# A change to a kernel

A Trainium2 kernel in raw Bass. Each change is traced through the code before it is run; then its result is given, and at the end why.

## The inputs

From the reference program:

~~~python
D_MODEL = 1024
BATCH = 1
SEQ = 512
DEPTH = 2
DEC_BATCH = 8
DEC_SEQ = 1
PAST_LEN = 2048
PAGE_SIZE = 128
N_EVEN = (DEPTH + 1) // 2
N_ODD = DEPTH // 2
D_FF = ((8 * D_MODEL // 3 + 127) // 128) * 128
RMS_EPS = 1e-6
ROPE_THETA = 10000.0
CHUNK = 128
Q_BLOCK = 128
RET_HEADS = 4
RET_DK = D_MODEL // 8
RET_DV = D_MODEL // 4
SSM_HEADS = 16
SSM_HEAD_DIM = 64
SSM_D_INNER = SSM_HEADS * SSM_HEAD_DIM
SSM_STATE = 64
SSM_GROUPS = 2
CONV_W = 4
CONV_DIM = SSM_D_INNER + 2 * SSM_GROUPS * SSM_STATE
HYB_IN = 2 * RET_HEADS * RET_DK + 2 * RET_HEADS * RET_DV + SSM_D_INNER + CONV_DIM + SSM_HEADS
HYB_MIX = RET_HEADS * RET_DV + SSM_D_INNER
MLA_HEADS = 16
Q_LORA = 512
KV_LORA = 256
QK_NOPE = 64
QK_ROPE = 32
V_DIM = 64
MLA_IN = Q_LORA + KV_LORA + QK_ROPE
MLA_SCALE = (QK_NOPE + QK_ROPE) ** -0.5
kernel_name = 'hybrid_retention_ssd_mla_macaron_step'
~~~

The reference program's inputs, by name, type and shape:

~~~text
x_prompt: float32 [1, 512, 1024]
x_sample: float32 [8, 1, 1024]
state_ret: float32 [1, 8, 4, 128, 256]
state_ssm: float32 [1, 8, 16, 64, 64]
state_conv: float32 [1, 8, 3, 1280]
cache_ckv: float32 [1, 160, 128, 256]
cache_krope: float32 [1, 160, 128, 32]
page_table: int32 [8, 16]
norm_ffn1: float32 [2, 1024]
ffn1_w_in: float32 [2, 1024, 5632]
ffn1_w_out: float32 [2, 2816, 1024]
norm_mix: float32 [2, 1024]
norm_ffn2: float32 [2, 1024]
ffn2_w_in: float32 [2, 1024, 5632]
ffn2_w_out: float32 [2, 2816, 1024]
hyb_w_in: float32 [1, 1024, 5392]
hyb_w_out: float32 [1, 2048, 1024]
hyb_conv_w: float32 [1, 4, 1280]
hyb_conv_b: float32 [1, 1280]
hyb_dt_bias: float32 [1, 16]
hyb_a_log: float32 [1, 16]
hyb_d_skip: float32 [1, 16]
hyb_norm_w: float32 [1, 1024]
mla_w_in: float32 [1, 1024, 800]
mla_q_norm_w: float32 [1, 512]
mla_kv_norm_w: float32 [1, 256]
mla_w_uq: float32 [1, 512, 1536]
mla_w_uk: float32 [1, 256, 16, 64]
mla_w_uv: float32 [1, 256, 16, 64]
mla_w_o: float32 [1, 1024, 1024]
final_norm_w: float32 [1024]
~~~

## The kernel

This version passes the check below. Parts that the changes do not touch are left out, as marked.

~~~python
import numpy as np
import concourse.bass as bass
from concourse import mybir
from contextlib import ExitStack
F32 = mybir.dt.float32
F32R = mybir.dt.float32r
I32 = mybir.dt.int32
ALU = mybir.AluOpType
ACT = mybir.ActivationFunctionType
AX = mybir.AxisListType
P = 128
D = 1024
KD = D // P
NP_ = 512
NS = 8
T = NP_ + NS
TH = T // 2
TQ = T // 4
NTT = NP_ // P
FF = 2816
KF = FF // P
# ... lines 22 to 26 left out
SH, SHD = 16, 64
CONV_W = 4
XBC = 10
MH, NOPE, ROPE, VD = 16, 64, 32, 64
QL, KVL = 512, 256
MLA_SCALE = (NOPE + ROPE) ** -0.5
NEG = -1e30
R = 4
CW = 4 * P
BLOB = 2 * KVL + ROPE
# ... lines 37 to 47 left out
        self.first, self.count = {}, {}
        self.chunks = []
        self.order = []
    def step(self, name, chunks=0, unused=0):
        s = self.n % 2
        self.set_of[name], self.turn_of[name] = s, self.turns[s]
        self.turns[s] += 1
        self.n += 1
        self.first[name], self.count[name] = len(self.chunks), chunks + unused
        for c in range(chunks):
            self.chunks.append((name, c == chunks - 1, True))
        for c in range(unused):
            self.chunks.append((name, False, False))
        self.order.append(name)
# ... lines 62 to 69 left out
    plan = Plan()
# ... lines 71 to 95 left out
    for g, after in enumerate(("ssm xT0", "ssm xT1", "ssm prep")):
# ... lines 97 to 140 left out
def mla_steps(plan):
# ... lines 142 to 145 left out
    plan.step("mla cnorm")
    for g in range(8):
        plan.step(("uq", g), 2)
# ... lines 149 to 165 stand in the diff
    plan = make_plan(phases)
    NCH = len(plan.chunks)
    BASE = 16512
    cursor = [BASE]
    def at(name, shape, offset, dtype=F32):
        return nc.alloc_sbuf_tensor_at(name, shape, dtype, offset=offset)
# ... lines 172 to 175 left out
    XT, _ = sb("residual", [P, KD, T])
    XH, XH_OFF = sb("x_high", [P, KD, T], F32R)
    XL, XL_OFF = sb("x_low", [P, KD, T], F32R)
    WRAW, _ = sb("w_raw", [P, R, CW])
    WH, WH_OFF = sb("w_high", [P, R, CW], F32R)
    WL, _ = sb("w_low", [P, R, CW], F32R)
    RSTD, RSTD_OFF = sb("rstd", [P, T])
# ... lines 183 to 188 left out
    HT, HT_OFF = sb("hidden", [P, 2, T])
    PV, _ = sb("vectors", [P, V_COLS])
    CON, _ = sb("constants", [P, 5, P])
    REGION = cursor[0]
    IDENT, ONES, UPTO, AFTER, NEGM = (CON[:, i, :] for i in range(5))
    HH = at("hidden_high", [P, KF, T], REGION, F32R)
    HL = at("hidden_low", [P, KF, T], REGION + KF * T * 4, F32R)
    PS = nc.alloc_psum_tensor("psum", [P, 8, 512], F32)
    stack = ExitStack()
    sem = lambda name: stack.enter_context(nc.semaphore(name))
    w_loaded = [sem(f"w_loaded{i}") for i in range(R)]
    w_high = sem("w_high_done")
    w_split = sem("w_split_done")
    w_used = sem("w_used")
# ... lines 203 to 215 left out
    def bank0(step):
        return 4 * plan.set_of[step]
    def acc(step, banks=4):
# ... lines 219 to 221 left out
    def wait_full(eng, step, i=None):
        n = plan.turn_of[step] + 1
        eng.wait_ge(acc_full[plan.set_of[step]], n if i is None else n + i)
    def wait_free(eng, step, i=None):
        n = plan.turn_of[step] + 1
        eng.wait_ge(acc_free[plan.set_of[step]], n if i is None else n + i)
    def acquire(pe, step, i=None):
        n = plan.turn_of[step]
        if n:
            pe.wait_ge(acc_free[plan.set_of[step]], n if i is None else n + i)
# ... lines 232 to 241 left out
    def slot_free(eng, n, i=None, used=0, split=0):
        if n < R:
            return
        step, last, real = plan.chunks[n - R]
        if not real:
            eng.wait_ge(w_split, n - R + 1 if i is None else split * i + (n - R + 1))
        elif last:
            wait_full(eng, step, i)
        else:
            k = plan.used_through(n - R)
            eng.wait_ge(w_used, k if i is None else used * i + k)
    def split_high(act, n, i=None, used=0, split=0, per_slot=0):
# ... lines 254 to 257 left out
        nc.scalar.activation(WH[:, slot, :], WRAW[:, slot, :], ACT.Copy).then_inc(w_high, 1)
    def split_low(dve, n, i=None, per=0):
        slot = n % R
        dve.wait_ge(w_high, n + 1 if i is None else per * i + (n + 1))
        nc.vector.tensor_tensor(WL[:, slot, :], WRAW[:, slot, :], WH[:, slot, :].bitcast(F32),
                                ALU.subtract).then_inc(w_split, 1)
    def gemm(pe, step, mtiles, ktiles, rhs, i=None, split=0, before_k=None, cols=TH):
        acquire(pe, step, i)
        first, b0 = plan.first[step], bank0(step)
        blocks = [(k, m) for k in range(ktiles) for m in range(mtiles)]
        for c in range((len(blocks) + 3) // 4):
            n = first + c
            slot = n % R
            for j, (k, m) in enumerate(blocks[4 * c:4 * c + 4]):
                if before_k and m == 0:
                    before_k(k)
                if j == 0:
                    pe.wait_ge(w_split, n + 1 if i is None else split * i + (n + 1))
                wh, wl = (w[:, slot, j * P:(j + 1) * P] for w in (WH, WL))
                xh, xl = rhs(k)
                for w, x, start, stop in ((wh, xh, k == 0, False), (wh, xl, False, False),
                                          (wl, xh, False, k == ktiles - 1)):
                    for half in range(2):
                        mm = nc.tensor.matmul(PS[:, b0 + 2 * m + half, 0:cols], w,
                                              x[:, half * cols:(half + 1) * cols], start=start, stop=stop)
            if 4 * c + 4 >= len(blocks):
                mm.then_inc(acc_full[plan.set_of[step]], 1)
            else:
                mm.then_inc(w_used, 1)
    def x_rhs(k):
        return XH[:, k, :], XL[:, k, :]
    def pe_stats(pe, step, nn):
        pe.wait_ge(squares_added, 4 * (nn + 1))
        b0 = bank0(step)
# ... lines 292 to 299 left out
    e.AFTER, e.GU, e.GU_OFF, e.IDENT, e.NEGM, e.ONES = AFTER, GU, GU_OFF, IDENT, NEGM, ONES
    e.PS, e.PV, e.REGION, e.RSTD, e.SQS_OFF, e.RSTD_OFF = PS, PV, REGION, RSTD, SQS_OFF, RSTD_OFF
    e.SQT_OFF, e.UPTO, e.VT_OFF, e.WH, e.WH_OFF, e.WL = SQT_OFF, UPTO, VT_OFF, WH, WH_OFF, WL
    e.XH, e.XH_OFF, e.XL, e.acc, e.acc_free = XH, XH_OFF, XL, acc, acc_free
    e.acc_full, e.acquire, e.at, e.bank0, e.first_wait = acc_full, acquire, at, bank0, first_wait
    e.gemm, e.halves, e.io, e.nc, e.nn_of = gemm, halves, io, nc, nn_of
    e.out_stored, e.pe_stats, e.phases, e.plan, e.sem = out_stored, pe_stats, phases, plan, sem
    e.w_split, e.w_used, e.wait_free, e.wait_full, e.x_rhs = w_split, w_used, wait_free, wait_full, x_rhs
# ... lines 308 to 345 left out
    def _(pe):
        def ffn(f):
# ... lines 348 to 356 left out
            for g in (0, 1):
                gemm(pe, (f, "out", g), 2, KF, h_rhs,
                     before_k=(lambda k: pe.wait_ge(hl_done, done - KF + k + 1)) if g == 0 else None)
# ... lines 360 to 372 left out
    def _(act):
# ... lines 374 to 396 left out
        def hidden_high(f, g, i=None):
# ... lines 398 to 400 left out
            src = HT[:, g % 2, :] if i is None else HT[:, g % 2:g % 2 + 1, :]
# ... lines 402 to 453 left out
    def _(dve):
# ... lines 455 to 460 left out
        def link(ins):
            seq[0] += 1
            ins.then_inc(dve_seq, 1)
            dve.wait_ge(dve_seq, seq[0])
# ... lines 465 to 472 left out
        def stats(step, nn):
            dve.wait_ge(stats_full, nn + 1)
            b0 = bank0(step)
# ... lines 476 to 481 left out
        def gate_up(f, g, i=None):
# ... lines 483 to 485 left out
            for m in range(2):
                ins = nc.vector.tensor_tensor(out[:, 2 * m:2 * m + 2, :], acc(step)[:, 2 * m:2 * m + 2, :],
# ... lines 488 to 494 left out
        def hidden_low(f, g, i=None):
            n = KF * ffn_index[f] + g + 1
            dve.wait_ge(hh_done, n if i is None else 2 * i + n)
            if i is None:
                out, hi, src = HL[:, g, :], HH[:, g, :], HT[:, g % 2, :]
            else:
                tile = bass.ds(2 * i + g, 1)
                out, hi, src = HL[:, tile, :], HH[:, tile, :], HT[:, g % 2:g % 2 + 1, :]
# ... lines 503 to 547 left out
        env.splits, env.lows, env.stats, env.residual, env.link, env.seq = splits, lows, stats, residual, link, seq
# ... lines 549 to 597 left out
def lay_out(q, phases=PHASES):
# ... lines 599 to 601 left out
    for ph in phases:
# ... lines 603 to 605 left out
        elif ph == "hyb":
# ... lines 607 to 609 left out
            wo = a["hyb_w_out"][0]
# ... lines 611 to 623 left out
    rows = lambda v: np.broadcast_to(v, (P, SH))
# ... lines 625 to 649 left out
def hyb_parts(e):
    nc, io, plan, at, sem, PS = e.nc, e.io, e.plan, e.at, e.sem, e.PS
    REGION, ZONE = e.REGION, e.RSTD_OFF
    IDENT, ONES, UPTO, AFTER, PV, RSTD = e.IDENT, e.ONES, e.UPTO, e.AFTER, e.PV, e.RSTD
    acc, bank0, halves = e.acc, e.bank0, e.halves
    wait_full, wait_free, acquire = e.wait_full, e.wait_free, e.acquire
    full = lambda step: e.acc_full[plan.set_of[step]]
    free = lambda step: e.acc_free[plan.set_of[step]]
    nn = e.nn_of["hyb"]
    before = e.phases[nn - 1] if nn else None
    XH, XL = e.XH, e.XL
# ... lines 661 to 744 left out
    os_done, osh_done, osl_done = sem("ret_samples_gated"), sem("ret_samples_out_high"), sem("ret_samples_out_low")
    def pe(pe):
        def transposes(step, items, waits=()):
            acquire(pe, step)
            for w in waits:
                w()
            for out, src in items:
                k = src.shape[0]
                mm = nc.tensor.transpose(out, src, IDENT[0:k, 0:k])
            mm.then_inc(full(step), 1)
# ... lines 755 to 780 left out
        def ssm_scores(c):
# ... lines 782 to 785 left out
            for g in range(2):
                rows = slice(64 * g, 64 * g + 64)
# ... lines 788 to 802 left out
        def ssm_values(c):
# ... lines 804 to 810 left out
            if c:
                pe.wait_ge(sst_done, c)
                for h in (h8 + 8 * g for pair in range(4) for g in range(2) for h8 in (2 * pair + g, 2 * pair + 1 - g)):
                    rows = slice(64 * (h // 8), 64 * (h // 8) + 64)
# ... lines 815 to 827 left out
        def ssm_sample_outer(k):
# ... lines 829 to 832 left out
            for j in range(4):
                rows = slice(32 * j, 32 * j + 6)
# ... lines 835 to 872 left out
        def ret_sample_outer(p):
# ... lines 874 to 877 left out
            for h in range(RH):
                for j in range(2):
                    k, q = divmod(2 * p + j, 4)
                    rows = slice(32 * q, 32 * q + 3)
# ... lines 882 to 901 left out
        hin(16, before_k=e.first_wait(pe, nn))
# ... lines 903 to 951 left out
        step = "ssm norm"
# ... lines 953 to 959 left out
        step = "ret norm"
# ... lines 961 to 971 left out
        step = "ret spread"
# ... lines 973 to 980 left out
        step = "ssm spread"
# ... lines 982 to 1060 left out
        step = "ssm prep"
# ... lines 1062 to 1094 left out
        step = "ret sT"
# ... lines 1096 to 1179 left out
    def dve(dve, a):
        link = a.link
# ... lines 1182 to 1213 left out
        def rotate(g):
            wait_free(dve, ("hin", g))
            for m in range(2):
# ... lines 1217 to 1219 left out
                src = RAW[:, g % 2, m, :]
# ... lines 1221 to 1227 left out
        def x_tokens(v):
# ... lines 1229 to 1231 left out
            for jt in range(NTT):
                out = XTOK[:, jt, v * 512:(v + 1) * 512].rearrange("p (t h d) -> p t h d", t=4, h=2)
                ins = nc.vector.tensor_tensor(out, PS[:, b:b + 4, jt * P:(jt + 1) * P].rearrange("p t (h d) -> p t h d", h=2),
# ... lines 1235 to 1245 left out
        step = ("hin", 21)
# ... lines 1247 to 1257 left out
        step = "ssm dtT"
# ... lines 1259 to 1306 left out
        step = "ssm prep"
# ... lines 1308 to 1316 left out
        for g in range(2):
            rows = slice(64 * g, 64 * g + 64)
# ... lines 1319 to 1337 left out
        for c in range(NTT):
# ... lines 1339 to 1359 left out
            else:
                for g in range(2):
                    rows = slice(64 * g, 64 * g + 64)
                    s = SST[rows, :].rearrange("p (h d) -> p h d", h=8)
                    ins = nc.vector.tensor_tensor(s, s, DEX[rows, 1, c * SH + 8 * g:c * SH + 8 * g + 8]
# ... lines 1365 to 1369 left out
            for g in range(2):
                x = XS[:, 4 * g:4 * g + 4, tok]
                ins = nc.vector.tensor_tensor(x, x, PS[:, b + g, :].rearrange("p (t i) -> p t i", t=4), ALU.add)
# ... lines 1373 to 1381 left out
        step = "ret sT"
# ... lines 1383 to 1387 left out
        def ret_tokens(h):
# ... lines 1389 to 1398 left out
            for jt in range(NTT):
                n = NP_ - jt * P
                ins = nc.vector.tensor_tensor(ST[:, soff[jt]:soff[jt] + n], PS[:, b + jt, 0:n], SEG[:, h, 0:n], ALU.mult)
            ins.then_inc(free(step), 1)
        def sample_state(p):
# ... lines 1404 to 1407 left out
            for h in range(RH):
                s = S0[:, j:j + 2, h, :]
                ps = PS[:, b + h // 2:b + h // 2 + 3:2, (h % 2) * RDV:(h % 2 + 1) * RDV]
                ins = nc.vector.scalar_tensor_tensor(s, s, float(1.0 - 2.0 ** (-5 - h)), ps, ALU.mult, ALU.add)
# ... lines 1412 to 1417 left out
        for i in range(4):
# ... lines 1419 to 1423 left out
            if i == 0:
# ... lines 1425 to 1427 left out
                turned = PS[:, b:b + 2, :].rearrange("p k (t j r) -> p t k j r", t=4, j=4)
                for g in range(2):
                    x = XS[:, 4 * g:4 * g + 4, NP_:T].rearrange("p t (k j) -> p t k j", k=2)
                    ins = nc.vector.tensor_tensor(x, x, turned[:, :, :, :, g], ALU.add)
# ... lines 1432 to 1454 left out
        step = "ssm norm"
# ... lines 1456 to 1459 left out
        step = "ret norm"
# ... lines 1461 to 1473 left out
        step = "ret spread"
        wait_full(dve, step)
        b = bank0(step)
        for h in range(RH):
            o = OB[:, 2 * h:2 * h + 2, 0:NP_]
            ins = nc.vector.tensor_tensor(o, o, PS[:, b + h:b + h + 1, :].broadcast_to([P, 2, NP_]), ALU.mult)
# ... lines 1480 to 1485 left out
        step = "ssm spread"
        wait_full(dve, step)
        b = bank0(step)
        for t in range(0, 8, 2):
            y = XS[:, t:t + 2, :].rearrange("p m (b t) -> p m b t", b=2)
            q = b + 2 * (t // 4)
            ins = nc.vector.tensor_tensor(y, y, PS[:, q:q + 2, 0:TH].unsqueeze(1).broadcast_to([P, 2, 2, TH]), ALU.mult)
# ... lines 1493 to 1508 left out
        ins = gate_ret(3)
# ... lines 1510 to 1531 left out
        nc.vector.tensor_tensor(XL[:, :, NP_:T], OB[:, :, NP_:T], XH[:, :, NP_:T].bitcast(F32), ALU.subtract).then_inc(osl_done, 1)
# ... lines 1533 to 1542 left out
    def pool(pool, a):
        def store(dst, src):
            pool.dma_start(dst, src).then_inc(e.out_stored, 16)
            a.stores[0] += 1
        def sample_rows(dst, parts, loaded_sem, row0=0, cols=slice(None), src=slice(None)):
            for k in range(2):
                for r, part in enumerate(parts):
                    pool.dma_start(dst[row0 + r:row0 + r + 97:32, k, cols], part[4 * k:4 * k + 4, src]).then_inc(loaded_sem, 16)
# ... lines 1551 to 1612 left out
        wait_free(pool, ("ret O", 3))
# ... lines 1614 to 1651 left out
def mla_parts(e):
    nc, io, plan, at, sem, PS = e.nc, e.io, e.plan, e.at, e.sem, e.PS
    REGION, GU_OFF, ZONE = e.REGION, e.GU_OFF, e.RSTD_OFF
    IDENT, NEGM, ONES, PV, RSTD = e.IDENT, e.NEGM, e.ONES, e.PV, e.RSTD
    acc, bank0, halves = e.acc, e.bank0, e.halves
    wait_full, wait_free, acquire = e.wait_full, e.wait_free, e.acquire
    full = lambda step: e.acc_full[plan.set_of[step]]
    free = lambda step: e.acc_free[plan.set_of[step]]
# ... lines 1660 to 1667 stand in the diff
    KRX = at("rotary_parts", [P, T], REGION + 41600)
    KRB = at("rotary_second", [P, T], REGION + 43680)
    TABK = at("key_table", [P, T], REGION + 45760)
# ... lines 1671 to 1673 left out
    PT = at("probs_by_key", [P, 1280], REGION + 53824)
    SCP = at("sample_probs", [P, 2 * PAGE], REGION + 58944)
    OLAT = at("sample_out_latent", [P, 2, MH, NS], REGION + 59968)
# ... lines 1677 to 1683 stand in the diff
    OS = [at("sample_out0", [P, KVL], REGION + 69312), at("sample_out1", [P, KVL], REGION + 60992)]
    PGT = at("page_numbers", [1, NS * NPG], REGION + 87744, I32)
    BLOBS = [at("cache_pages0", [P, 4, 2, BLOB], REGION + 88512), at("cache_pages1", [P, 4, 2, BLOB], REGION + 70336),
             at("cache_pages2", [P, 4, 2, BLOB], ZONE + 10240)]
    WUV = at("w_uv_f32", [P, 2, MH * VD], REGION + 70336)
    WUKT = at("w_uk_by_head", [NOPE, MH, KVL], e.XH_OFF)
    KTT = at("keys", [P, MH, NP_], e.XH_OFF)
# ... lines 1691 to 1700 left out
    OTS = little("sample_out", [P, 8, NS])
    MX = little("row_max", [P, 2, NTT])
    LS = little("row_sum", [P, 2, NTT])
    RL = little("row_rcp", [P, 2, NTT])
    KRN = little("new_rotary_key", [P, NS])
# ... lines 1706 to 1712 left out
    LT = little("sample_sum", [P, 2])
    loaded, wuk_loaded, wuv_loaded = sem("mla_tables_loaded"), sem("w_uk_loaded"), sem("w_uv_loaded")
    page_loaded = [sem(f"cache_pages_loaded{i}") for i in range(3)]
    lsq_done, xqh_done, xq_done = sem("latent_squares_done"), sem("q_high_done"), sem("q_low_done")
# ... lines 1717 to 1719 left out
    mx_done, oh_done, ol_done = sem("row_max_done"), sem("out_high_done"), sem("out_low_done")
    ckb_done, init_full, init_free = sem("new_rows_by_head_done"), sem("sample_start_full"), sem("sample_start_read")
    qk_full, turn_full, pv_full = sem("sample_scores_full"), sem("sample_probs_turned"), sem("sample_values_full")
# ... lines 1723 to 1728 stand in the diff
    SA, SB = PS[:, bank0(("att S", 1)) + 3, :], PS[:, bank0(("att TO", 0)) + 3, :]
    def sp(sp, weight_chunks):
        weight_chunks(0, plan.first[("wo", 0)])
        weight_chunks(plan.first[("wo", 0)], None)
    def pe(pe):
        def transposes(step, items, waits=()):
            acquire(pe, step)
            for w in waits:
                w()
            for out, src in items:
                k = src.shape[0]
                mm = nc.tensor.transpose(out, src, IDENT[0:k, 0:k])
            mm.then_inc(full(step), 1)
        e.gemm(pe, ("min", 0), 2, KD, e.x_rhs, before_k=e.first_wait(pe, nn))
# ... lines 1743 to 1746 left out
        step = "mla cnorm"
# ... lines 1748 to 1750 left out
        for which, tiles in enumerate((range(4), range(4, 6))):
# ... lines 1752 to 1755 left out
        mm.then_inc(full(step), 1)
        for g in range(8):
            e.gemm(pe, ("uq", g), 2, 4, lambda k: (XQH[:, k, :], XQL[:, k, :]),
                   before_k=(lambda k: pe.wait_ge(xq_done, k + 1)) if g == 0 else None)
        step = "smp qlat"
        acquire(pe, step)
# ... lines 1762 to 1776 stand in the diff
                out = SB[:, KVL + 4 * B:KVL + 4 * B + 4]
# ... lines 1778 to 1784 stand in the diff
                for ct in range(2):
                    mm = nc.tensor.transpose((SB, SA)[B][:, ct * P:(ct + 1) * P],
                                             CKB[:, ct, 4 * B:4 * B + 4, :].rearrange("p s h -> p (s h)"), IDENT)
            mm.then_inc(init_full, 1)
        def sample_scores(c):
            B, blob = c // 8, BLOBS[c % 3]
# ... lines 1791 to 1795 left out
            for ct in range(2):
                for j in range(4):
                    nc.tensor.matmul(SA[32 * j:32 * j + 32, 0:2 * PAGE], QLT[:, ct, 4 * B + j, :],
                                     blob[:, j, :, ct * P:(ct + 1) * P], start=ct == 0, stop=False)
# ... lines 1800 to 1806 stand in the diff
            pe.wait_ge(sp_done, c + 1)
            if c:
                pe.wait_ge(pts_done, c)
            for p in range(2):
                mm = nc.tensor.transpose(SA[:, (2 + p) * P:(3 + p) * P], SCP[:, p * P:(p + 1) * P], IDENT)
            mm.then_inc(turn_full, 1)
        def sample_values(c):
            blob = BLOBS[c % 3]
            pe.wait_ge(pts_done, c + 1)
            if c:
                pe.wait_ge(merged, c)
            for p in range(2):
                for j in range(4):
                    mm = nc.tensor.matmul(SB[32 * j:32 * j + 32, 0:KVL], PTS[:, p, 32 * j:32 * j + 32],
                                          blob[:, j, p, KVL:2 * KVL], start=p == 0, stop=p == 1)
            mm.then_inc(pv_full, 1)
# ... lines 1823 to 1828 stand in the diff
            b = bank0(step)
            for ct in range(2):
                n = plan.first[step] + ct
                pe.wait_ge(e.w_split, n + 1)
                for tt in range(NTT):
                    kh, kl = (k[:, ct, tt * P:(tt + 1) * P] for k in (CKH, CKL))
                    wh, wl = e.WH[:, n % R, :], e.WL[:, n % R, :]
                    for k, w, st, sp_ in ((kh, wh, ct == 0, False), (kh, wl, False, False), (kl, wh, False, ct == 1)):
                        mm = nc.tensor.matmul(PS[:, b + tt, :], k, w, start=st, stop=sp_)
                mm.then_inc(e.w_used if ct == 0 else full(step), 1)
        def scores(h):
            step = ("att S", h)
            acquire(pe, step)
# ... lines 1842 to 1858 stand in the diff
                sample_scores(h)
            step = ("att TO", h)
            acquire(pe, step)
# ... lines 1862 to 1865 left out
            if h:
                wait_free(pe, ("att TO", h - 1))
            if h < MH:
                wait_free(pe, ("att S", h))
# ... lines 1870 to 1872 left out
            for it in range(NTT):
                for jt in range(it + 1):
                    n = block_of(it, jt)
                    if h:
                        mm = nc.tensor.matmul(values[:, it * VD:(it + 1) * VD], PT[:, n * P:(n + 1) * P],
                                              V[:, jt, (h - 1) * VD:h * VD], start=jt == 0, stop=jt == it)
                    if h < MH and n < 8:
                        turn(n)
            if h < MH:
                turn(8)
                mm = turn(9)
# ... lines 1884 to 1895 stand in the diff
        for B in range(2):
            for ct in range(2):
# ... lines 1898 to 1904 stand in the diff
        pe.wait_ge(wuv_loaded, 16)
        b = bank0(step)
        for h in range(MH):
            for ct in range(2):
# ... lines 1909 to 1918 stand in the diff
            if g == 0:
                a.stats(nn)
            wait_free(act, ("min", g))
            nc.scalar.activation(SQC[:, 2 * g:2 * g + 2, :], CQF[:, 2 * g:2 * g + 2, :], ACT.Square).then_inc(lsq_done, 1)
            for m in range(2):
                t = 2 * g + m
                nc.scalar.activation(XQH[:, t, :], CQF[:, t, :], ACT.Copy,
# ... lines 1926 to 1930 left out
        nc.scalar.activation(SQC[:, 4:6, :], CKF[:], ACT.Square).then_inc(lsq_done, 1)
# ... lines 1932 to 1936 left out
        act.wait_ge(lv_done, 2)
        nc.scalar.activation(R2[:, 1], V2[:, 1], ACT.Sqrt).then_inc(lr_done, 1)
        a.splits(2)
# ... lines 1940 to 1947 stand in the diff
            step = ("uv", g)
            wait_full(act, step)
            b = bank0(step)
# ... lines 1951 to 1962 stand in the diff
                                           accum_out=LS[:, h % 2, it:it + 1])
            ins.then_inc(free(step), 1)
        def sample_exps(c):
# ... lines 1966 to 1969 left out
            if c >= 2:
                act.wait_ge(merged, c - 1)
            before_max = SNEW[:, c // 8:c // 8 + 1] if c % 8 == 0 else MN[:, (c + 1) % 2:(c + 1) % 2 + 1]
# ... lines 1973 to 1994 stand in the diff
                wait_full(act, ("wo", 3))
                for p in range(3):
                    a.highs(nn + 1, p)
            wait_free(act, ("wo", g))
# ... lines 1999 to 2001 left out
    def dve(dve, a):
        link = a.link
        def latent(g, out):
# ... lines 2005 to 2007 left out
            nc.vector.tensor_tensor(halves(out[:, 1, :]), acc(step)[:, 2:4, :], halves(RSTD[:]),
                                    ALU.mult).then_inc(free(step), 1)
            wait_free(dve, step)
        def uq(g):
            step = ("uq", g)
            wait_full(dve, step)
            for m in range(2):
                ins = nc.vector.tensor_tensor(halves(Q[:, 2 * g + m, :]), acc(step)[:, 2 * m:2 * m + 2, :], halves(TAB[:]),
                                              ALU.mult)
            ins.then_inc(free(step), 1)
            a.splits(2)
        for g in range(2):
# ... lines 2020 to 2025 left out
            for m in range(2):
                t = 2 * g + m
                dve.wait_ge(xqh_done, t + 1)
                nc.vector.scalar_tensor_tensor(XQL[:, t, :], CQF[:, t, :], PV[:, V_QNORM + t:V_QNORM + t + 1],
                                               XQH[:, t, :].bitcast(F32), ALU.mult, ALU.subtract).then_inc(
# ... lines 2031 to 2036 left out
        step = ("min", 3)
        wait_full(dve, step)
        nc.vector.tensor_tensor(halves(KRX[64:128, :]), PS[64:128, bank0(step):bank0(step) + 2, 0:TH],
                                halves(TABK[64:128, :]), ALU.mult).then_inc(free(step), 1)
# ... lines 2041 to 2048 left out
        step = "mla cnorm"
# ... lines 2050 to 2052 left out
        nc.vector.tensor_scalar(halves(V2[:, 1, :]), PS[:, b + 2:b + 4, 0:TH], 1.0 / KVL, EPS, ALU.mult,
                                ALU.add).then_inc(free(step), 1)
        wait_free(dve, step)
        nc.vector.reciprocal(V2[:, 0], V2[:, 0]).then_inc(lv_done, 1)
# ... lines 2057 to 2059 left out
        nc.vector.reciprocal(V2[:, 1], V2[:, 1]).then_inc(lv_done, 1)
# ... lines 2061 to 2065 left out
        for t in range(2):
            dve.wait_ge(ckh_done, t + 1)
            nc.vector.tensor_tensor(CKL[:, t, :], CKF[:, t, :], CKH[:, t, :].bitcast(F32), ALU.subtract).then_inc(ck_done, 1)
        for g in range(2, 8):
            uq(g)
        wait_free(dve, ("uq", 7))
# ... lines 2072 to 2088 stand in the diff
        for g in range(4):
            step = ("uk", g)
            wait_full(dve, step)
            b = bank0(step)
            for m in range(2):
                for hh in range(2):
                    ins = nc.vector.tensor_copy(KTT[0:64, 4 * g + 2 * m + hh, :].rearrange("p (a t) -> p a t", a=2),
# ... lines 2096 to 2112 stand in the diff
                nc.vector.tensor_copy(OS[B][:], (SB, SA)[B][:, 0:KVL])
            link(nc.vector.tensor_tensor(SN2[:], SB[:, KVL:KVL + 8].rearrange("p (b j) -> p b j", b=2),
                                         PV[:, V_SEL:V_SEL + 4].unsqueeze(1).broadcast_to([P, 2, 4]), ALU.mult))
            nc.vector.memset(LT[:], 1.0)
            link(nc.vector.tensor_reduce(SNEW[:], SN2[:], AX.X, ALU.add))
            dve.sem_inc(init_free, 1)
        def sample_max(c):
# ... lines 2120 to 2128 left out
            nc.vector.tensor_scalar(NMX[:, u:u + 1], MN[:, u:u + 1], -MLA_SCALE, None, ALU.mult).then_inc(nm_done, 1)
# ... lines 2130 to 2134 left out
        def sample_merge(c):
            B, u = c // 8, c % 2
            dve.wait_ge(pv_full, c + 1)
            if c:
                dve.wait_ge(merged, c)
# ... lines 2140 to 2145 stand in the diff
            if h + 1 < MH:
                maxima(h + 1)
            if h:
# ... lines 2149 to 2154 stand in the diff
            step = ("att TO", h)
            wait_full(dve, step)
            b = bank0(step)
            if h:
                ins = nc.vector.tensor_tensor(Q[:, (h - 1) // 2 * 2, 0:NP_].rearrange("p (i g d) -> p i g d", i=NTT, g=2)[:, :, (h - 1) % 2, :],
                                              PS[:, b + 2, NTT * VD:2 * NTT * VD].rearrange("p (i d) -> p i d", i=NTT),
                                              RL[:, (h - 1) % 2, :].unsqueeze(2).broadcast_to([P, NTT, VD]), ALU.mult)
            if 0 < h < MH:
                link(ins)
            if h < MH:
                ins = nc.vector.tensor_copy(PT[:], PS[:, b:b + 3, :].rearrange("p a n -> p (a n)")[:, 0:1280])
            ins.then_inc(free(step), 1)
            wait_free(dve, step)
            if h < NCK:
# ... lines 2169 to 2179 stand in the diff
        for B in range(2):
# ... lines 2181 to 2200 stand in the diff
                wait_full(dve, ("wo", 3))
                a.lows(nn + 1, 0)
                a.lows(nn + 1, 1)
            a.residual(("wo", g), g, 1.0)
# ... lines 2205 to 2207 left out
    def pool(pool, a):
        def store(dst, src):
            pool.dma_start(dst, src).then_inc(e.out_stored, 16)
# ... lines 2211 to 2226 left out
        pool.dma_start(WUKT[:], io["w_uk_by_head"]).then_inc(wuk_loaded, 16)
        pool.wait_ge(kr_done, 2)
        store(io["kr"], KRT[64:96, :])
        nc.gpsimd.tensor_copy(KTT[64:128, :, :], KRT[64:128, 0:NP_].unsqueeze(1).broadcast_to([64, MH, NP_])).then_inc(krr_done, 1)
# ... lines 2231 to 2241 left out
        pool.wait_ge(pv_full, NCK - 2)
# ... lines 2243 to 2248 left out
def lay_out_mla(a, tile):
    f = np.float32
    pos = np.concatenate([np.arange(NP_), np.full(NS, PAST)]).astype(f)
    half = ROPE // 2
# ... lines 2253 to 2287 left out
~~~

## The check

Each version is built for the chip and then run in the instruction-level simulator with its race detector on. The run must end, and the outputs must be finite and agree with the reference within bounds. A version can fail by a data race, a semaphore race, a deadlock, NaN or inf, wrong values, a read of memory that it has not written, or a refusal by the build. The simulator fills memory that was never written with NaN and refuses most reads of bytes that still belong to an earlier tile.

## Change 1, to the kernel above

~~~diff
--- before.py
+++ after.py
@@ -149,17 +149,17 @@
     plan.step("smp qlat")
     for g in range(4):
         plan.step(("uk", g), 1)
+        if g == 1:
+            plan.step("smp qT")
     for g in range(2):
         plan.step(("uv", g), 2)
     plan.step(("att S", 0))
     for h in range(MH + 1):
-        if h + 1 < MH:
-            plan.step(("att S", h + 1))
+        plan.step(("att S", h + 1) if h + 1 < MH else ("att OT", h + 1 - MH))
         plan.step(("att TO", h))
     plan.step("smp T")
-    plan.step("att OT0")
+    plan.step(("att OT", 2))
     plan.step("smp O")
-    plan.step("att OT1")
     for g in range(4):
         plan.step(("wo", g), 4)
 def program(nc, io, phases=PHASES):
@@ -1660,8 +1660,10 @@
     nn = e.nn_of["mla"]
     before = e.phases[nn - 1] if nn else None
     XH, XL = e.XH, e.XL
-    Q = at("queries", [P, MH, T], REGION)
-    CKF = at("kv_latent", [P, 2, T], REGION + 33280)
+    QF = at("queries", [P, (MH + 2) * T], REGION)
+    Q = QF[:, 0:MH * T].rearrange("p (h t) -> p h t", h=MH)
+    CKF = QF[:, MH * T:].rearrange("p (c t) -> p c t", c=2)
+    QLW = at("sample_q_latent_rows", [P, 1024], REGION + 37440)
     V = at("values", [P, NTT, MH * VD], REGION + 37440)
     TAB = at("query_scale", [P, T], REGION + 37440)
     TABR = at("rope_table", [P, T], REGION + 39520)
@@ -1677,7 +1679,9 @@
     CQF = at("q_latent", [P, 4, T], REGION + 62144)
     XQH = at("q_latent_high", [P, 4, T], REGION + 70464, F32R)
     XQL = at("q_latent_low", [P, 4, T], REGION + 78784, F32R)
-    QRM = at("sample_q_rotary", [P, 4, NS, 32], REGION + 62144)
+    QRM = at("sample_q_rotary", [P, NS, 32], REGION + 62144)
+    IDR = at("identity_r", [P, P], REGION + 63168, F32R)
+    NGR = at("negative_r", [P, P], REGION + 63680, F32R)
     QLT = at("sample_q_latent", [P, 2, NS, 32], REGION + 66240)
     PTS = at("sample_probs_by_key", [P, 2, P], REGION + 68288)
     CKB = at("new_rows_by_head", [P, 2, NS, 32], REGION + 68288)
@@ -1723,6 +1727,9 @@
     init_ready = sem("sample_start_ready")
     nm_done, sp_done = sem("sample_less_max_done"), sem("sample_probs_done")
     pts_done, merged, os_done = sem("sample_probs_by_key_done"), sem("sample_out_merged"), sem("sample_out_normed")
+    s_part, masks_done = sem("scores_block_full"), sem("masks_ready")
+    S_ORDER = (3, 0, 2, 1)
+    OT_TILES = [(0, 3), (3, 6), (6, 8)]
     block_of = lambda it, jt: it * (it + 1) // 2 + jt
     s_place = [(1, 384), (2, 0), (1, 0), (0, 0)]
     NCK = 2 * NS
@@ -1762,15 +1769,21 @@
         wait_free(pe, ("uq", 7))
         pe.wait_ge(wuk_loaded, 16)
         b = bank0(step)
-        for h in range(MH):
-            for ct in range(2):
-                mm = nc.tensor.matmul(PS[:, b + ct, h * NS:(h + 1) * NS], WUKT[:, h, ct * P:(ct + 1) * P],
-                                      Q[0:NOPE, h, NP_:T], start=True, stop=True)
+        for hg in range(4):
+            for j in range(4):
+                h = 4 * hg + j
+                q = h * T + NP_
+                mm = nc.tensor.matmul(PS[32 * j:32 * j + 32, b + hg // 2, (hg % 2) * KVL:(hg % 2 + 1) * KVL],
+                                      QF[0:NOPE, q:q + 32], WUKT[:, h, :], start=True, stop=True)
         mm.then_inc(full(step), 1)
+        def latent_turns():
+            b = bank0("smp qT")
+            transposes("smp qT", [(PS[:, b + n // 4, (n % 4) * P:(n % 4 + 1) * P], QLW[:, n * P:(n + 1) * P]) for n in range(8)],
+                       [lambda: wait_free(pe, "smp qlat")])
         def sample_start():
             wait_free(pe, ("uv", 0))
             wait_free(pe, ("uv", 1))
-            wait_free(pe, "smp qlat")
+            wait_free(pe, "smp qT")
             pe.wait_ge(init_ready, 1)
             for B in range(2):
                 four = slice(4 * B, 4 * B + 4)
@@ -1778,7 +1791,7 @@
                 for ct in range(2):
                     nc.tensor.matmul(out, QLT[:, ct, four, :].rearrange("p s h -> p (s h)"),
                                      CKF[:, ct, NP_ + 4 * B:NP_ + 4 * B + 4], start=ct == 0, stop=False)
-                nc.tensor.matmul(out, QRM[:, 0, four, :].rearrange("p s h -> p (s h)"), KRN[:, four],
+                nc.tensor.matmul(out, QRM[:, four, :].rearrange("p s h -> p (s h)"), KRN[:, four],
                                  start=False, stop=True)
             pe.wait_ge(ckb_done, 1)
             for B in range(2):
@@ -1800,7 +1813,8 @@
             for r in range(4):
                 for j in range(4):
                     out = SA[32 * j:32 * j + 32, 0:2 * PAGE].rearrange("p (g k) -> p g k", g=2)[:, :, 32 * r:32 * r + 32]
-                    mm = nc.tensor.matmul(out, QRM[:, r, 4 * B + j, :], blob[:, j, :, 2 * KVL:BLOB],
+                    rows = slice(32 * r, 32 * r + 32)
+                    mm = nc.tensor.matmul(out, QRM[rows, 4 * B + j, :], blob[rows, j, :, 2 * KVL:BLOB],
                                           start=False, stop=r == 3)
             mm.then_inc(qk_full, 1)
         def sample_turns(c):
@@ -1823,6 +1837,8 @@
         for g in range(4):
             e.gemm(pe, ("uk", g), 2, 2, lambda k: (CKH[:, k, :], CKL[:, k, :]), cols=NP_ // 2,
                    before_k=(lambda k: pe.wait_ge(ck_done, k + 1)) if g == 0 else None)
+            if g == 1:
+                latent_turns()
         for g in range(2):
             step = ("uv", g)
             acquire(pe, step)
@@ -1842,17 +1858,27 @@
             if h == 0:
                 wait_free(pe, ("uk", 3))
                 pe.wait_ge(krr_done, 1)
-            b = bank0(step)
-            for it in range(NTT):
+                pe.wait_ge(masks_done, 1)
+            b = bank0(step)
+            for it in S_ORDER:
                 n, (bank, col) = (it + 1) * P, s_place[it]
                 nc.tensor.matmul(PS[:, b + bank, col:col + n], Q[:, h, it * P:n], KTT[:, h, 0:n], start=True, stop=False)
-                mm = nc.tensor.matmul(PS[:, b + bank, col + it * P:col + n], IDENT, NEGM, start=False, stop=True)
-            mm.then_inc(full(step), 1)
+                mm = nc.tensor.matmul(PS[:, b + bank, col + it * P:col + n], IDR[:], NGR[:], start=False, stop=True)
+                if it:
+                    mm.then_inc(s_part if it > 1 else full(step), 1)
+        def out_transposes(v):
+            t0, t1 = OT_TILES[v]
+            b = bank0(("att OT", v))
+            transposes(("att OT", v), [(PS[:, b + t - t0, it * P:(it + 1) * P], Q[:, 2 * t, it * P:(it + 1) * P])
+                                       for t in range(t0, t1) for it in range(NTT)],
+                       [lambda: wait_free(pe, ("att TO", 2 * t1))])
         scores(0)
         sample_start()
         for h in range(MH + 1):
             if h + 1 < MH:
                 scores(h + 1)
+            else:
+                out_transposes(h + 1 - MH)
             if h:
                 sample_values(h - 1)
             if h < NCK:
@@ -1884,12 +1910,6 @@
             mm.then_inc(full(step), 1)
             if h < NCK:
                 sample_turns(h)
-        def out_transposes(v):
-            b = bank0(f"att OT{v}")
-            transposes(f"att OT{v}", [(PS[:, b + t, it * P:(it + 1) * P],
-                                       Q[:, 8 * v + 2 * t, it * P:(it + 1) * P])
-                                      for t in range(4) for it in range(NTT)],
-                       [lambda: wait_free(pe, ("att TO", MH))])
         step = "smp T"
         acquire(pe, step)
         pe.wait_ge(os_done, 1)
@@ -1898,7 +1918,7 @@
                 mm = nc.tensor.transpose(PS[:, bank0(step), (2 * B + ct) * P:(2 * B + ct + 1) * P],
                                          OS[B][:, ct * P:(ct + 1) * P], IDENT)
         mm.then_inc(full(step), 1)
-        out_transposes(0)
+        out_transposes(2)
         step = "smp O"
         acquire(pe, step)
         wait_free(pe, "smp T")
@@ -1909,10 +1929,30 @@
                 mm = nc.tensor.matmul(PS[64 * (h % 2):64 * (h % 2) + 64, b, (h // 2) * NS:(h // 2 + 1) * NS],
                                       WUV[:, ct, h * VD:(h + 1) * VD], OLAT[:, ct, h, :], start=ct == 0, stop=ct == 1)
         mm.then_inc(full(step), 1)
-        out_transposes(1)
-        for g in range(4):
-            e.gemm(pe, ("wo", g), 2, KD, e.x_rhs,
-                   before_k=(lambda k: pe.wait_ge(ol_done, 1) if k < 4 else wait_free(pe, "att OT1")) if g == 0 else None)
+        def wo_first():
+            step = ("wo", 0)
+            acquire(pe, step)
+            b0 = bank0(step)
+            for half in range(2):
+                cols = slice(half * TH, (half + 1) * TH)
+                if half:
+                    pe.wait_ge(ol_done, 4)
+                for k in range(KD):
+                    n = plan.first[step] + k // 2
+                    for m in range(2):
+                        if not half and m == 0:
+                            if k % 2 == 0:
+                                pe.wait_ge(e.w_split, n + 1)
+                            pe.wait_ge(ol_done, 1 if k < 3 else 2 if k < 6 else 3)
+                        j = 2 * (k % 2) + m
+                        wh, wl = (w[:, n % R, j * P:(j + 1) * P] for w in (e.WH, e.WL))
+                        for w, x, start, stop in ((wh, XH, k == 0, False), (wh, XL, False, False), (wl, XH, False, k == KD - 1)):
+                            mm = nc.tensor.matmul(PS[:, b0 + 2 * m + half, 0:TH], w, x[:, k, cols], start=start, stop=stop)
+                    if half and k % 2:
+                        mm.then_inc(e.w_used if k < KD - 1 else full(step), 1)
+        wo_first()
+        for g in range(1, 4):
+            e.gemm(pe, ("wo", g), 2, KD, e.x_rhs)
     def act(act, a):
         for g in range(2):
             a.splits(2 if g else 4)
@@ -1940,8 +1980,15 @@
         act.wait_ge(ckn_done, 2)
         for t in range(2):
             nc.scalar.activation(CKH[:, t, :], CKF[:, t, :], ACT.Copy).then_inc(ckh_done, 1)
+        act.wait_ge(xq_done, 4)
+        nc.scalar.activation(IDR[:], IDENT, ACT.Copy)
+        nc.scalar.activation(NGR[:], NEGM, ACT.Copy).then_inc(masks_done, 1)
         for g in range(6):
             a.splits(2)
+        step = "smp qlat"
+        wait_full(act, step)
+        b = bank0(step)
+        nc.scalar.activation(QLW[:], PS[:, b:b + 2, :].rearrange("p a c -> p (a c)"), ACT.Copy).then_inc(free(step), 1)
         for g in range(4):
             a.splits(1)
         for g in range(2):
@@ -1951,12 +1998,12 @@
             nc.scalar.activation(V[:, :, g * 512:(g + 1) * 512], PS[:, b:b + 4, :], ACT.Copy).then_inc(free(step), 1)
         def exps(h):
             step = ("att S", h)
-            act.wait_ge(mx_done, h + 1)
             if h >= 2:
                 wait_full(act, ("att TO", h - 2))
                 wait_free(act, ("att TO", h - 2))
             b = bank0(step)
-            for it in range(NTT):
+            for n, it in enumerate((3, 2, 0, 1)):
+                act.wait_ge(mx_done, 3 * h + (1, 2, 2, 3)[n])
                 n0, (bank, col) = block_of(it, 0) * P, s_place[it]
                 ins = nc.scalar.activation(PB[h % 2][:, n0:n0 + (it + 1) * P], PS[:, b + bank, col:col + (it + 1) * P],
                                            ACT.Exp, bias=MX[:, h % 2, it:it + 1], scale=MLA_SCALE,
@@ -1973,22 +2020,25 @@
             nc.scalar.activation(CORR[:, u:u + 1], before_max, ACT.Exp, bias=NMX[:, u:u + 1], scale=MLA_SCALE)
             nc.scalar.activation(SCP[:], SA[:, 0:2 * PAGE], ACT.Exp, bias=NMX[:, u:u + 1], scale=MLA_SCALE,
                                  accum_out=LC[:, u:u + 1]).then_inc(sp_done, 1)
+        def turned_high(v):
+            t0, t1 = OT_TILES[v]
+            step = ("att OT", v)
+            wait_full(act, step)
+            b = bank0(step)
+            nc.scalar.activation(XH[:, t0:t1, 0:NP_], PS[:, b:b + t1 - t0, :], ACT.Copy).then_inc(oh_done, 1)
         exps(0)
         for h in range(MH + 1):
             if h + 1 < MH:
                 exps(h + 1)
+            else:
+                turned_high(h + 1 - MH)
             if h < NCK:
                 sample_exps(h)
             if 2 <= h < 2 + R:
                 a.splits(1)
-        for v in range(2):
-            step = f"att OT{v}"
-            wait_full(act, step)
-            b = bank0(step)
-            nc.scalar.activation(XH[:, 4 * v:4 * v + 4, 0:NP_], PS[:, b:b + 4, :], ACT.Copy).then_inc(oh_done, 1)
-            if v == 0:
-                wait_free(act, "smp O")
-                nc.scalar.activation(XH[:, :, NP_:T], OTS[:], ACT.Copy).then_inc(oh_done, 1)
+        turned_high(2)
+        wait_free(act, "smp O")
+        nc.scalar.activation(XH[:, :, NP_:T], OTS[:], ACT.Copy).then_inc(oh_done, 1)
         for g in range(4):
             a.splits(2)
             if g == 3:
@@ -2072,17 +2122,12 @@
         nc.vector.memset(QLT[:], 0.0)
         nc.vector.memset(QRM[:], 0.0)
         link(nc.vector.tensor_copy(QT2[64:96], Q[96:128, :, NP_:T]))
-        step = "smp qlat"
-        wait_full(dve, step)
-        b = bank0(step)
-        for ct in range(2):
-            ins = nc.vector.tensor_copy(QLT[:, ct, :, 0:MH], PS[:, b + ct, 0:MH * NS].rearrange("p (h b) -> p b h", b=NS))
-        ins.then_inc(free(step), 1)
-        link(nc.vector.tensor_tensor(QRM[0:32, 0, :, 0:MH], Q[64:96, :, NP_:T].rearrange("p h s -> p s h"),
+        link(nc.vector.tensor_tensor(QRM[0:32, :, 0:MH], Q[64:96, :, NP_:T].rearrange("p h s -> p s h"),
                                      QT2[64:96].rearrange("p h s -> p s h"), ALU.add))
         for r in range(1, 4):
-            ins = nc.vector.tensor_copy(QRM[32 * r:32 * r + 32, r, :, 0:MH], QRM[0:32, 0, :, 0:MH])
+            ins = nc.vector.tensor_copy(QRM[32 * r:32 * r + 32, :, 0:MH], QRM[0:32, :, 0:MH])
         ins.then_inc(init_ready, 1)
+        wait_full(dve, "smp qlat")
         for ct in range(2):
             ins = nc.vector.tensor_copy(CKB[:, ct], CKF[:, ct, NP_:T].unsqueeze(2).broadcast_to([P, NS, 32]))
         ins.then_inc(ckb_done, 1)
@@ -2096,17 +2141,32 @@
                                                 PS[64 * hh:64 * hh + 64, b + 2 * m:b + 2 * m + 2, 0:NP_ // 2])
             ins.then_inc(free(step), 1)
             a.splits(1)
+            if g == 1:
+                step = "smp qT"
+                wait_full(dve, step)
+                b = bank0(step)
+                turned = PS[:, b:b + 2, :].rearrange("p a (g c j i) -> p c (a g) j i", g=2, c=2, j=4)
+                for ct in range(2):
+                    ins = nc.vector.tensor_copy(QLT[:, ct, :, 0:MH].rearrange("p b (g j) -> p g j b", g=4),
+                                                turned[:, ct, :, :, 0:NS])
+                ins.then_inc(free(step), 1)
         def maxima(h):
             step = ("att S", h)
-            wait_full(dve, step)
+            b = bank0(step)
             if h >= 2:
                 wait_free(dve, ("att S", h - 2))
-            b = bank0(step)
-            for it in range(NTT):
+            for it in S_ORDER:
                 bank, col = s_place[it]
+                if it == 1:
+                    wait_full(dve, step)
+                else:
+                    dve.wait_ge(s_part, 2 * h + (1 if it == 3 else 2))
                 ins = nc.vector.tensor_reduce(MX[:, h % 2, it:it + 1], PS[:, b + bank, col:col + (it + 1) * P], AX.X, ALU.max)
-            link(ins)
-            nc.vector.tensor_scalar(MX[:, h % 2, :], MX[:, h % 2, :], -MLA_SCALE, None, ALU.mult).then_inc(mx_done, 1)
+                if it == 0:
+                    continue
+                link(ins)
+                mx = MX[:, h % 2, 0:3:2] if it == 2 else MX[:, h % 2, it:it + 1]
+                nc.vector.tensor_scalar(mx, mx, -MLA_SCALE, None, ALU.mult).then_inc(mx_done, 1)
         def sample_start():
             dve.wait_ge(init_full, 1)
             for B in range(2):
@@ -2140,6 +2200,15 @@
             nc.vector.scalar_tensor_tensor(LT[:, B:B + 1], LT[:, B:B + 1], CORR[:, u:u + 1], LC[:, u:u + 1], ALU.mult, ALU.add)
             nc.vector.scalar_tensor_tensor(OS[B][:], OS[B][:], CORR[:, u:u + 1], SB[:, 0:KVL], ALU.mult,
                                            ALU.add).then_inc(merged, 1)
+        def turned_low(v):
+            t0, t1 = OT_TILES[v]
+            step = ("att OT", v)
+            dve.wait_ge(oh_done, v + 1)
+            b = bank0(step)
+            nc.vector.tensor_tensor(XL[:, t0:t1, 0:NP_], PS[:, b:b + t1 - t0, :], XH[:, t0:t1, 0:NP_].bitcast(F32),
+                                    ALU.subtract).then_inc(free(step), 1)
+            wait_free(dve, step)
+            dve.sem_inc(ol_done, 1)
         maxima(0)
         sample_start()
         for h in range(MH + 1):
@@ -2149,6 +2218,12 @@
                 sample_merge(h - 1)
             if h < NCK:
                 sample_max(h)
+            else:
+                dve.wait_ge(merged, NCK)
+                link(nc.vector.reciprocal(LT[:], LT[:]))
+                for B in range(2):
+                    ins = nc.vector.tensor_scalar(OS[B][:], OS[B][:], LT[:, B:B + 1], None, ALU.mult)
+                ins.then_inc(os_done, 1)
             if h < MH:
                 wait_free(dve, ("att S", h))
                 link(nc.vector.reciprocal(RL[:, h % 2, :], LS[:, h % 2, :]))
@@ -2169,11 +2244,8 @@
                 sample_probs_by_key(h)
             if 2 <= h < 2 + R:
                 a.splits(1)
-        dve.wait_ge(merged, NCK)
-        link(nc.vector.reciprocal(LT[:], LT[:]))
-        for B in range(2):
-            ins = nc.vector.tensor_scalar(OS[B][:], OS[B][:], LT[:, B:B + 1], None, ALU.mult)
-        ins.then_inc(os_done, 1)
+            if h == NCK - 1:
+                turned_low(0)
         step = "smp T"
         wait_full(dve, step)
         turned = PS[:, bank0(step), :].rearrange("p (b c j g) -> p b c g j", b=2, c=2, j=4)
@@ -2181,20 +2253,13 @@
             for ct in range(2):
                 ins = nc.vector.tensor_copy(OLAT[:, ct, :, 4 * B:4 * B + 4], turned[:, B, ct, 0:MH, :])
         ins.then_inc(free(step), 1)
-        for v in range(2):
-            step = f"att OT{v}"
-            dve.wait_ge(oh_done, 2 * v + 1)
-            b = bank0(step)
-            nc.vector.tensor_tensor(XL[:, 4 * v:4 * v + 4, 0:NP_], PS[:, b:b + 4, :], XH[:, 4 * v:4 * v + 4, 0:NP_].bitcast(F32),
-                                    ALU.subtract).then_inc(free(step), 1)
-            if v == 0:
-                step = "smp O"
-                wait_full(dve, step)
-                nc.vector.tensor_copy(OTS[:].rearrange("p t b -> p (t b)"), PS[:, bank0(step), 0:64]).then_inc(free(step), 1)
-                dve.wait_ge(oh_done, 2)
-                wait_free(dve, "att OT0")
-                nc.vector.tensor_tensor(XL[:, :, NP_:T], OTS[:], XH[:, :, NP_:T].bitcast(F32),
-                                        ALU.subtract).then_inc(ol_done, 1)
+        turned_low(1)
+        turned_low(2)
+        step = "smp O"
+        wait_full(dve, step)
+        nc.vector.tensor_copy(OTS[:].rearrange("p t b -> p (t b)"), PS[:, bank0(step), 0:64]).then_inc(free(step), 1)
+        dve.wait_ge(oh_done, 4)
+        nc.vector.tensor_tensor(XL[:, :, NP_:T], OTS[:], XH[:, :, NP_:T].bitcast(F32), ALU.subtract).then_inc(ol_done, 1)
         for g in range(4):
             a.splits(2)
             if g == 3:
~~~

### Trace

1. Diff in order.
- Plan: adds "smp qT" after ("uk", 1). The OT steps become ("att OT", 0..2), two inside the head loop and one between "smp T" and "smp O".
- Layout: QF merges Q and CKF. New QLW, IDR and NGR; QRM shrinks.
- New semaphores s_part and masks_done; S_ORDER; OT_TILES.
- PE: qlat with swapped operands into quadrants, latent_turns, rotary rows per quadrant, f32r mask matmul, partial score signals, out_transposes moved, wo_first.
- ACT: masks, the QLW copy, exps order, turned_high.
- DVE: qlat copy removed, qT copy added, maxima in parts, turned_low, os_done block moved into the loop.

2. Layout. QF is 18*520*4 = 37440 bytes, ending where CKF ended (33280+4160). QLW takes 4096 bytes, 37440 to 41536, over TAB and TABR and ahead of V's data. QRM is 8*32*4 = 1024 bytes, so IDR starts at 63168, NGR at 63680 and ends at 64192, below QLT at 66240. Could IDR overwrite live CQF? ACT waits `xq_done, 4`, the four low-part reads by DVE; ACT's own earlier reads fed steps already consumed. No overlap is found in the printed names.

3. Query latent. Head 15 reads columns 15*520+512 = 8312 to 8344, inside 9360; the extra 24 columns are the start of CKF. For heads 0 to 14 the extras are the next head's queries. All are written once uq7 is free. The output is 32 rows by 256 columns at bank b+hg//2: hg 0 and 1 share bank b, hg 2 and 3 share bank b+1, with disjoint columns. Every matmul has start and stop, so nothing needs an older partial sum. ACT writes QLW after full and increments free; PE's turns wait for free; DVE reads i in 0:NS only. Chunk index 2g+c matches "(g c j i)", since row 32j+i becomes a column after the turn. The indices agree.

4. QLW against TAB: DVE's last TAB read is uq7, and PE issues qlat after `wait_free(pe, ("uq", 7))`. QLW against V: ACT writes V after uv full, which PE reaches after the QLW turns. Could TABR still be read? Its reader lines are left out; kr work precedes the uq tail in the visible DVE order, so nothing printed shows a conflict.

5. Rotary scores. QRM now holds the same 32 rows in each quadrant, and `rows = slice(32 * r, ...)` limits both operands to K=32. The old zero-padded form gave the same sum. However, the matmul at (r=0, j=3) and the one at (r=1, j=0) lie in different row tiles and write one bank. The Trainium skill's PSUM page says different row tiles must not access one bank at the same time, and measured the error for the same bank and quadrant. Here the same quadrant recurs four matmuls later. Whether the check's detector models this is not shown; it stays a possible fault.

6. Partial scores. PE order is 3, 0, 2, 1, in banks 0, 1, 1, 2. s_part becomes 2h+1 after tile 3 and 2h+2 after tile 2; tile 1 raises full. DVE waits 2h+1 for tile 3 and 2h+2 for tiles 0 and 2. For h=0 these are 1, 2, 2; for h=15, 31, 32, 32. Could DVE read bank 1 while PE writes it? Tile 0 waits for tile 2, so no. mx_done gets three increments a head; exps waits 3h+1, 3h+2, 3h+2, 3h+3 for tiles 3, 2, 0, 1, matching `MX[..., 0:3:2]` on the second increment.

7. Sets. `s = self.n % 2` alternates strictly. Call the set of S1 x and the other y. From S1 the order is S1 x, TO0 y, S2 x, ..., S15 x, TO14 y. Then ("att OT", 0) x, TO15 y, ("att OT", 1) x, TO16 y, "smp T" x, ("att OT", 2) y, "smp O" x, ("wo", 0) y. OT0 and OT1 use banks 0 to 2 of x, leaving SA in bank 3 alone.

8. Who frees each x step near the end? S15 is freed by ACT in exps(15). OT0 is freed by turned_low(0), called at `if h == NCK - 1`, h=15. PE's OT1 at h=16 acquires after that: DVE reaches turned_low(0) once `oh_done >= 1`, which ACT gives at its h=15. ACT's turned_high(0) needs PE's OT0, issued at PE's h=15 after `wait_free(pe, ("att TO", 6))`. This chain moves.

9. Next, PE's `step = "smp T"; acquire(pe, step)`. acquire waits `acc_free[set] >= turn_of`, hence for every earlier x step, OT1 among them. Who increments free for OT1? turned_high(1) only raises oh_done. The sole increment is in turned_low(1): `ALU.subtract).then_inc(free(step), 1)`.

10. Where does DVE issue turned_low(1)? The loop calls only turned_low(0). After the loop comes `step = "smp T"` and `wait_full(dve, step)`, then the OLAT copies, and only then `turned_low(1)`. If OT1 has turn t in x, "smp T" has turn t+1. PE waits for free >= t+1; free stands at t. DVE waits for full >= t+2; full stands at t+1 after OT1. PE raises it only by the smp T transposes that come after its acquire. Could another increment supply the count? qlat is now freed once, by ACT, qT once, by DVE, and the old DVE free for qlat is gone. TO16 is in y. No spare increment is visible.

11. Could DVE pass smp T earlier by another route? os_done comes from the loop at h=16 and gates PE only after its acquire, so it does not help. The two queues wait on each other on every schedule.

12. wo_first. Its ol_done waits of 1, 2, 3 and 4 match the tile groups 0-2, 3-5, 6-7 and the samples; the final increments replace gemm's, at k = 1, 3, 5 to w_used and k = 7 to full. It is never reached.

13. Weighing: the row-tile adjacency of step 5 is possible but not established. The crossed waits of steps 9 and 10 are certain: PE needs OT1's bank set released, DVE releases it only after smp T. The forecast is that the kernel hangs at "smp T".

Verdict before the run: it deadlocks (chance of passing: 3 in 100).

### Result

The version failed with a data race.

~~~text
PsumBankConflict: PSUM bank conflict (core 0): PE WRITE(psum) and the earlier PE WRITE(psum) both use PSUM bank 7, partitions 0-31, and nothing orders them: the earlier instruction is PE instruction #13851 and engine PE is only synchronized with PE instructions through #13834. PSUM collision: two Tensor Engine matmuls from different row tiles (stationary operands at SBUF partitions 0 and 32, tiling mode 32x32) write the same PSUM bank quadrant (partitions 0-31 and 0-31) without ordering. The PE array runs different row tiles of one tiling mode concurrently; on trn2 this is NRT error 1004 (PSUM_COLLISION) at 4 or more fp32 columns per matmul and silently wrong sums at 1-2 columns.
Prior Instruction I-9731 :  PE Matmult out=[dt.float32@psum_set+3584:[[4096, 32], [128, 2], [1, 32]]] in=[dt.float32@cache_pages0_163_set+512:[[4352, 32], [544, 2], [1, 32]], dt.float32@sample_q_rotary_154_set:[[256, 32], [1, 32]]] start_tensor_calc=False stop_tensor_calc=False tile_size=(32, 32) tile_position=(0, 0) 
Current Instruction I-9735 :  PE Matmult out=[dt.float32@psum_set+3616:[[4096, 32], [128, 2], [1, 32]]] in=[dt.float32@cache_pages0_163_set+139776:[[4352, 32], [544, 2], [1, 32]], dt.float32@sample_q_rotary_154_set+8192:[[256, 32], [1, 32]]] start_tensor_calc=False stop_tensor_calc=False tile_size=(32, 32) tile_position=(32, 0) 
~~~

## Trying a fix

Step 5 found it: `QRM[rows, 4 * B + j, :]` at r=0 and r=1 gives row tiles 0 and 32 in bank 7, partitions 0-31 (I-9731, I-9735). A wait between r passes keeps the layout. The patch also mends steps 9-11's crossed wait.

~~~diff
--- before.py
+++ after.py
@@ -1729,4 +1729,5 @@
     pts_done, merged, os_done = sem("sample_probs_by_key_done"), sem("sample_out_merged"), sem("sample_out_normed")
     s_part, masks_done = sem("scores_block_full"), sem("masks_ready")
+    rows_done = sem("sample_row_tile_done")
     S_ORDER = (3, 0, 2, 1)
     OT_TILES = [(0, 3), (3, 6), (6, 8)]
@@ -1812,4 +1813,6 @@
                                      blob[:, j, :, ct * P:(ct + 1) * P], start=ct == 0, stop=False)
             for r in range(4):
+                if r:
+                    pe.wait_ge(rows_done, 3 * c + r)
                 for j in range(4):
                     out = SA[32 * j:32 * j + 32, 0:2 * PAGE].rearrange("p (g k) -> p g k", g=2)[:, :, 32 * r:32 * r + 32]
@@ -1817,4 +1820,6 @@
                     mm = nc.tensor.matmul(out, QRM[rows, 4 * B + j, :], blob[rows, j, :, 2 * KVL:BLOB],
                                           start=False, stop=r == 3)
+                if r < 3:
+                    mm.then_inc(rows_done, 1)
             mm.then_inc(qk_full, 1)
         def sample_turns(c):
@@ -2245,6 +2250,6 @@
             if 2 <= h < 2 + R:
                 a.splits(1)
-            if h == NCK - 1:
-                turned_low(0)
+            if h >= NCK - 1:
+                turned_low(h + 1 - NCK)
         step = "smp T"
         wait_full(dve, step)
@@ -2254,5 +2259,4 @@
                 ins = nc.vector.tensor_copy(OLAT[:, ct, :, 4 * B:4 * B + 4], turned[:, B, ct, 0:MH, :])
         ins.then_inc(free(step), 1)
-        turned_low(1)
         turned_low(2)
         step = "smp O"
~~~

Each pass r = 1 to 3 waits for 3c + r, and three increments a chunk supply exactly that, so no two row tiles overlap. At h=16 `turned_low(1)` frees OT1 before DVE waits for "smp T"; ACT's `turned_high(1)` precedes it without needing DVE's later work. Remaining risks are one more semaphore and `KRN` rows 32-127, which now meet nonzero `QRM` rows and are likely zero. Passing is favoured. Chance of passing: 80 in 100.

The patched version passed the check.

The patched version passed, though it was not run on a chip. The waits cure the collision and give up the overlap of the four row tiles. The `turned_low` hunks give OT1 its release before "smp T". No run had the waits without these hunks, so the hang they address was never shown. That `KRN` rows 32-127 are zero was a guess at left-out lines; the matching values bear it out within the check's bounds.

## Why change 1 failed

The deciding rule is on the Trainium skill's PSUM page and in the message: TensorE writes from different row tiles of one tiling mode into one bank and quadrant must be ordered, although they share a queue. Disjoint columns do not help. Before the change all 128 rows took part, with zeros outside block r, so these matmuls did not lie in different row tiles.

A chip would meet the fault too. Each matmul writes 64 fp32 columns, and the page measured error 1004 at four or more.

The trace in hindsight. Step 5 had the real cause, down to "the same quadrant recurs four matmuls later", and left it as "a possible fault". It left open whether the check models the rule and did not weigh that no wait separates the r iterations. The first `sample_scores` is also issued long before "smp T", so this fault is met first; step 13 ranked it below a later one.

The crossed wait of steps 9 and 10 follows from the printed code and would hang, but no run shows it: the race stopped the failing run earlier, and the patched version no longer has it.

To carry over. When a change cuts a matmul's contraction to slices of 32 or 64 partitions, check whether slices in different row tiles of one tiling mode write the same PSUM bank and quadrant with nothing but the queue to order them. Rank such a fault by where the instructions are issued, ahead of a hang that comes later.
